# A change to a kernel

A Trainium2 kernel in raw Bass. Each change is traced through the code before it is run; then its result is given, and at the end why.

## The inputs

From the reference program:

~~~python
D_MODEL = 1024
BATCH = 1
SEQ = 512
DEPTH = 2
GRID_W = 64
CTX_LEN = 256
N_MIXERS = 2
N_ATT = (DEPTH + 1) // 2
N_RWKV = DEPTH // 2
HEAD_DIM = 64
ATT_Q_HEADS = D_MODEL // HEAD_DIM
ATT_KV_HEADS = ATT_Q_HEADS // 4
ATT_GROUP = ATT_Q_HEADS // ATT_KV_HEADS
WINDOW = 128
BLOCK = 128
ROPE_BASE = 10000.0
RWKV_HEADS = D_MODEL // HEAD_DIM
DECAY_LORA = 64
ICLR_LORA = 64
GATE_LORA = 128
D_FF = 4 * D_MODEL
NORM_EPS = 1e-6
GN_EPS = 64e-5
NEG_INF = -1e30
F32 = jnp.float32
PLE_DIM = 256
N_EVEN = (DEPTH + 1) // 2
N_ODD = DEPTH // 2
DA_HEADS = 4
DA_HEAD_DIM = 64
DA_V_DIM = 2 * DA_HEAD_DIM
DA_QK_WIDTH = DA_HEADS * 2 * DA_HEAD_DIM
DA_WIDTH = DA_HEADS * DA_V_DIM
HG_HEADS = 4
HG_KDIM = 128
HG_VDIM = 128
HG_KWIDTH = HG_HEADS * HG_KDIM
HG_WIDTH = HG_HEADS * HG_VDIM
HG_CHUNK = 64
DL_HEADS = 16
DL_HEAD_DIM = D_MODEL // DL_HEADS
DL_PAIRS = ((128, 1), (512, 4), (2048, 16))
FFN_DIM = 4 * D_MODEL
ROPE_THETA = 500000.0
ROT_DIM = 64 // 4
ALPHA = (2 * DEPTH) ** 0.25
def setup_inputs(seed=0):
    out = dict(first_inputs(seed))
    for name, value in second_inputs(seed + 1).items():
        if name != "x":
            out[name + "_2"] = value
    return out
def setup_inputs(seed=0):
    import zlib
    import numpy as np
    out = dict(_drawn_inputs(seed))
    spreads = {}
    factors = {'ada_b': 2.792,
     'att_q_gain': 8.0,
     'att_k_gain': 8.0,
     'att_sink': 8.0,
     'rwkv_w1': 5.484,
     'rwkv_w2': 5.829,
     'rwkv_gn_g': 3.213,
     'rwkv_gn_b': 46.947,
     'da_lambda_2': 5.601,
     'da_subln_g_2': 64.0,
     'hg_lb_logits_2': 26.859,
     'hg_norm_g_2': 64.0,
     'ple_norm_g_2': 4.297,
     'ln1_g_2': 4.101,
     'ln1_b_2': 4.279,
     'ln2_g_2': 4.182,
     'ln2_b_2': 4.528}
    for name, (base, spread) in spreads.items():
        noise = np.random.default_rng([zlib.crc32(name.encode()), seed]).standard_normal(out[name].shape)
        drawn = base * np.exp(spread * noise) if base else spread * noise
        out[name] = jnp.asarray(drawn.astype(out[name].dtype))
    for name, factor in factors.items():
        out[name] = (out[name] * factor).astype(out[name].dtype)
    return out
~~~

## The kernel

This version passes the check below. Parts that the changes do not touch are left out, as marked.

~~~python
from contextlib import ExitStack
import math
import numpy as np
import concourse.bass as bass
from concourse import mybir
P = 128
F32 = mybir.dt.float32
F32R = mybir.dt.float32r
ALU = mybir.AluOpType
ACT = mybir.ActivationFunctionType
AX = mybir.AxisListType
MUL, ADD, SUB, MAX, MIN = ALU.mult, ALU.add, ALU.subtract, ALU.max, ALU.min
# ... lines 13 to 24 left out
    at = 0
# ... lines 26 to 40 left out
    def up(self, *key, by=1):
        self.n += by
        assert not self.final or self.value[key] == self.n, (self.name, key)
        self.value[key] = self.n
        return self.sem, by
    def at(self, *key):
        assert not self.final or key in self.value, (self.name, key)
        return self.sem, self.value.get(key, 1)
# ... lines 49 to 112 left out
def program(nc, ins, out_d, scratch):
# ... lines 114 to 119 left out
    def sig(name):
        sigs.append(Sig(ctx, nc, name))
        return sigs[-1]
    def after(e, *done):
        for s in done:
            e.wait_ge(*s.all())
# ... lines 126 to 266 left out
    def ada_add(e, n):
        l, part, pj = n // 24, n % 24 // 4, n % 4
        a = VCOLS[f"adab{l}"][0] + part * 8 + pj * 2
        e.wait_ge(*ad_tr.at(n))
        e.tensor_tensor(ADA[:, l, part, pj * 2:pj * 2 + 2, :],
                        ada_bank(n)[:, 256 + n % 2 * 4:260 + n % 2 * 4].rearrange("p (a b) -> p a b", b=2),
                        VEC[:, a:a + 2].unsqueeze(2).broadcast_to([P, 2, 2]), ADD).then_inc(*ad_dv.up(n))
        if part in (1, 4) and pj == 3:
# ... lines 275 to 277 left out
            e.tensor_scalar(m, ADA[:, l, part, :, :], 1.0, None, ADD).then_inc(*ad_dv.up("one", l, which))
# ... lines 279 to 281 left out
    class Norm:
        def __init__(self, name, st, src, hi, lo, segs, layer, which, banks, order, room=None):
# ... lines 284 to 356 left out
        def parts(self, e, s, x):
            def part(k):
# ... lines 359 to 370 left out
    HALF = [slice(0, 64), slice(64, P)]
    at_mm, at_ac, at_dv, at_po = sig("att_mm"), sig("att_act"), sig("att_dve"), sig("att_pool")
    ASTEP = {n: 8 + n // 3 * 2 + n % 3 - 1 for n in range(24) if n % 3}
    AUNITS = []
# ... lines 375 to 483 left out
    def qkv_act(e):
# ... lines 485 to 511 left out
        for t, (m, s) in enumerate(VTILES):
# ... lines 513 to 519 left out
            if t < 2:
                for g in (2 * t, 2 * t + 1):
                    rows, other = HALF[g % 2], HALF[1 - g % 2]
                    e.activation(KX[g % 2][rows, t, :], KT[rows, t, :], ACT.Copy).then_inc(*at_ac.up("kh", g))
# ... lines 524 to 529 left out
    def queries(e, n):
        g, q0 = AUNITS[n][0], AUNITS[n][1]
        rows = HALF[g % 2]
# ... lines 533 to 536 left out
    def qkv_dve(e):
# ... lines 538 to 566 left out
        for t, (m, s) in enumerate(VTILES):
# ... lines 568 to 571 left out
            if t < 2:
                for g in (2 * t, 2 * t + 1):
                    rows, other = HALF[g % 2], HALF[1 - g % 2]
# ... lines 575 to 578 left out
                    e.tensor_copy(KL[g % 2][other, t, :],
                                  KL[g % 2][rows, t, :].bitcast(F32)).then_inc(*at_dv.up("kl", g))
# ... lines 581 to 618 left out
    def att_pe(e):
        def scores(n):
            g, q0, blocks, nw, mask = AUNITS[n]
# ... lines 622 to 644 left out
        def values(kind, m, j):
            pair = att_pair(3 * m if kind == "main" else 3 * m + 2)
            blocks = AUNITS[pair[1]][2]
# ... lines 648 to 729 left out
    def att_pool(e):
        def low(n):
            g, q0 = AUNITS[n][0], AUNITS[n][1]
            rows, other = HALF[g % 2], HALF[1 - g % 2]
            e.wait_ge(*at_ac.at("qh", n))
            e.tensor_tensor(QS[n % 2][other, :, :], QT[rows, 4 * (g // 2):4 * (g // 2) + 4, q0:q0 + P],
                            QS[n % 2][rows, :, :].bitcast(F32), SUB).then_inc(*at_po.up("ql", n))
# ... lines 737 to 755 left out
    def att_dve(e):
# ... lines 757 to 769 left out
        def maxima(n):
            g, q0, blocks, nw, mask = AUNITS[n]
# ... lines 772 to 811 left out
    class Proj:
# ... lines 813 to 818 left out
        def waited(self, e, s, x):
            def part(k):
# ... lines 821 to 988 left out
    def ada1_tick(which, e, u):
# ... lines 990 to 997 left out
        elif u % 2 == 0:
# ... lines 999 to 1052 left out
    fn_ac, fn_dv = sig("fnorm_act"), sig("fnorm_dve")
    ft_mm, ft_ac, ft_dv = sig("feat_mm"), sig("feat_act"), sig("feat_dve")
    scn_in, lora_in, x_out, la_in = sig("scn_in"), sig("lora_in"), sig("x_saved"), sig("lora_a_in")
    tm_out = [sig(f"tile{i}_stored") for i in range(12)]
    at_in = [sig(f"rates{j}_in") for j in range(3)]
    r_out, bon_out = sig("r_stored"), sig("bonus_stored")
# ... lines 1059 to 1077 left out
    FT_ORDER = [(g, i, s) for g, (_, segs, us) in enumerate(MIXES) for i in range(len(us)) for s in range(len(segs))]
    def ft_bank(g, i, s):
        return B[FT_ORDER.index((g, i, s)) % 4][:, 0:MIXES[g][1][s][1]]
    def hseg(k, s, by=0):
# ... lines 1082 to 1088 left out
        at = MIX_ORDER.index(which)
# ... lines 1090 to 1118 left out
    def feat_pe(e):
        after(e, ad_dv)
# ... lines 1121 to 1126 left out
        def part(g, i, s, k):
# ... lines 1128 to 1134 left out
        def tiles(g, units, segs, between=lambda k: None):
# ... lines 1136 to 1139 left out
            for k in range(8):
                if units[0] == 0:
                    e.wait_ge(*ft_dv.at("mix", g, k))
                for i, s in todo:
                    if k == 0:
                        e.wait_ge(*w_lo.at(FU + MIXES[g][2][i]))
                    x = part(g, i, s, k)
# ... lines 1147 to 1150 left out
                elif last:
                    ft_mm.also("mixed", g, 7)
                between(k)
        def first_four():
            for k in range(8):
                e.wait_ge(*ft_dv.at("mix", GR, k))
                for i in range(4):
                    if k == 0 and i < 2 or k == 4 and i > 1:
                        e.wait_ge(*w_lo.at(FU + i))
                    if i < 2 or k > 4:
                        x = part(GR, i, 0, k)
                    elif k == 4:
                        for j in range(5):
                            x = part(GR, i, 0, j)
                    if k == 7:
                        x.then_inc(*ft_mm.up(*ft_key(GR, i, 0)))
        def side(n):
# ... lines 1168 to 1172 left out
            for s, (o, w, _) in enumerate(BOTH):
# ... lines 1174 to 1176 left out
        def decay(q):
            d, m, (o, n, c) = DECAYS[q]
            rows = slice(64 * d, 64 * d + 64)
# ... lines 1180 to 1184 left out
            elif q == 2:
                e.wait_ge(*ft_ac.at("bonus", 5))
            e.matmul(B[(4, 5, 7)[q % 3]][:, 0:n], W2[rows, m // 4, m % 4 * P:m % 4 * P + P], LR[0][rows, o:o + n],
                     start=True, stop=True).then_inc(*ft_mm.up("dec", q))
        def knorm(m):
            for s, (o, n, _) in enumerate(BOTH):
# ... lines 1191 to 1196 left out
        def rates(m):
            for s, (o, n, _) in enumerate(BOTH):
# ... lines 1199 to 1260 left out
    def feat_act(e):
        after(e, mlp0.mm, mlp0.dv, ad_dv)
# ... lines 1263 to 1273 left out
        def own(k):
            if k > 1:
                e.wait_ge(*ft_dv.at("mix", GR, k - 2))
            elif k == 0:
# ... lines 1278 to 1295 left out
        def lora(x):
            for s, (o, n, c) in enumerate(BOTH):
                e.wait_ge(*ft_mm.at("side", 8 * x + 7))
                rows = slice(0, P) if x else slice(0, 64)
                e.activation(LR[1 - x][rows, o:o + n], B[6 - 2 * x + s][rows, 0:n], (ACT.Copy, ACT.Tanh)[x]).then_inc(
                    *ft_ac.up("lora", x, s))
        def rates(m):
            for s, (o, n, c) in enumerate(BOTH):
# ... lines 1304 to 1307 left out
                elif m == 0:
# ... lines 1309 to 1311 left out
        def key(m):
            for s, (_, n, _) in enumerate(BOTH):
                if m > 1:
                    e.wait_ge(*ft_dv.at("kmod", m - 2, s))
                elif m == 0 and s == 0:
# ... lines 1317 to 1459 left out
    def feat_dve(e):
        after(e, mlp0.mm)
        after(e, n3.mm)
# ... lines 1463 to 1480 left out
        def mx(g, k):
            mu, segs, us = MIXES[g]
            mix_free(e, g, k)
            for s, (o, n, _) in enumerate(segs):
# ... lines 1485 to 1493 left out
        def side(n):
# ... lines 1495 to 1498 left out
            for s, (o, w, _) in enumerate(BOTH):
# ... lines 1500 to 1505 left out
        def floor(m):
            for s, (o, n, _) in enumerate(BOTH):
# ... lines 1508 to 1566 left out
        for j in range(4):
            if j == 0:
                e.wait_ge(*fn_ac.at("r", 1))
            e.tensor_tensor(H[:, 2 * j:2 * j + 2, T + 3:TT + 3], CR[:, 2 * j:2 * j + 2, :],
                            RS[:, T:TT].unsqueeze(1).broadcast_to([P, 2, TC]), MUL).then_inc(*fn_dv.up("mulc", j))
# ... lines 1572 to 1643 left out
    def feat_sp(e):
# ... lines 1645 to 1656 left out
        for m in range(8):
            for s, (o, n, _) in enumerate(BOTH):
# ... lines 1659 to 1715 left out
    IA, IR, IT = scratch["ia"], scratch["ir"], scratch["it"]
# ... lines 1717 to 1733 left out
    EYE = alloc(stW, [P, 16, 16], name="eye")
# ... lines 1735 to 1743 left out
    XA = [alloc(stW, [P, 8, CH], name="xa") for _ in range(2)]
    XT = [[alloc(stW, [P, 8, CH], name="xt") for _ in range(2)] for _ in range(2)]
    QQ = [alloc(stW, [P, 8, CH], name="qq") for _ in range(2)]
    ZZ = [alloc(stW, [P, 8, CH], name="zz") for _ in range(2)]
    SS = [alloc(stW, [P, 8, CH], name="ss") for _ in range(2)]
    YY = [alloc(stW, [P, 8, CH], name="yy") for _ in range(2)]
    IN16 = alloc(stW, [P, 16, 16], name="in16")
    RI = alloc(stW, [P, 16, 16], name="ri")
    RT = alloc(stW, [P, 16, 16], name="rt")
    TP = alloc(stW, [P, 16, 16], name="tp")
# ... lines 1754 to 1760 stand in the diff
    rd_bo, rd_y = sig("bonus_in"), [sig(f"y_in{d}") for d in range(2)]
    sn_a, sn_g, sn_r = sig("blocks_out"), sig("blocks_in"), sig("inverses_out")
    sn_set, sn_tab, sn_zero, x_back = sig("scan_set"), sig("scan_tables"), sig("scan_zeroed"), sig("x_back")
    CHUNKS = [[8, 9, 10, 11] + list(range(8)), [11, 10, 9, 8] + list(range(7, -1, -1))]
    NCH = 12
    MID = CH // 2 - 1
    def is_main(i):
        return i >= 4
    def is_late(i):
        return i >= NCH - 2
    def late_free(e):
        for d in range(2):
            e.wait_ge(*sn_dv[d].at("tilde", NCH - 1))
            e.wait_ge(*sn_mm[d].at("v", NCH - 1, 1))
    def scan_order():
        for i in range(-2, NCH):
            now, new, next_ = i >= 0, i + 2 < NCH, 0 <= i + 1 < NCH
            if new:
# ... lines 1779 to 1782 left out
            if new:
# ... lines 1784 to 1787 left out
            if new:
# ... lines 1789 to 1792 left out
            if next_:
# ... lines 1794 to 1798 left out
            if next_:
                yield "v", (1,), i + 1, 2
            if 0 <= i < NCH - 1:
# ... lines 1802 to 1810 left out
    SPLACE = {tile: n for n, tile in enumerate(TURNS)}
    def sbank(*tile):
        return B[tile[1]] if tile[0] == "y" else B[2 + SPLACE[tile] % 6]
    def sbank_free(e, *tile):
        if tile[0] == "y":
            if tile[2] > 4:
                e.wait_ge(*sn_ac[tile[1]].at("y", tile[2] - 1, 0))
        elif SPLACE[tile] >= 6:
            seg, d, i, k = TURNS[SPLACE[tile] - 6]
            if seg in ("bt", "v", "z", "u"):
                e.wait_ge(*sn_ac[d].at(seg, i, k))
            if seg not in ("bt", "v", "z"):
                e.wait_ge(*sn_dv[d].at(seg, i, k))
    def half(par):
        return slice(64 * par, 64 * par + 64)
    fl = lambda b: b[:, :].rearrange("p (a t) -> p a t", t=CH)
    def scan_start(e):
        after(e, ft_mm, ft_ac, ft_dv, r_out, bon_out, *tm_out)
    def blocks(t):
        return t.rearrange("d a p n -> (d a p) n")[:, 0:16 * CH].rearrange("p (i t) -> p i t", t=CH)[:, :, 0:16]
    def heads(t, d, par):
        return t[d, par].rearrange("(h b) n -> h (b n)", b=4)[:, 0:CH * CH].rearrange("h (s t) -> s h t", t=CH)
    def side(h, d):
        return half(h % 2 ^ d)
    def scan_pe(e):
# ... lines 1836 to 1838 left out
        def g(d, i):
            ar, bk, n2 = AR[d][i % 3], BK[d], 2 if is_main(i) else 1
            e.wait_ge(*sn_dv[d].at("tilde", i))
            e.wait_ge(*sn_ac[d].at("b2", i))
            for hf in range(2):
                for j in range(4):
                    for par in range(2):
                        h, rows = 8 * hf + 2 * j + par, half(par)
                        x = e.matmul(sbank("g", d, i, 2 * hf + par)[:, j * P:j * P + n2 * CH],
                                     bk[rows, h // 2, par:par + 2, :].rearrange("p a t -> p (a t)"),
                                     ar[rows, h // 2, 0:n2, :].rearrange("p a t -> p (a t)"), start=True, stop=True)
                x.then_inc(*sn_mm[d].up("g", i, hf))
        def bt(d, i):
            for j in range(8):
                for par in range(2):
                    x = e.transpose(sbank("bt", d, i, par)[:, j * CH:j * CH + CH],
                                    BK[d][half(par), j, par:par + 2, :].rearrange("p a t -> p (a t)"),
                                    ID[half(par), 64 * par:64 * par + 64])
            x.then_inc(*sn_mm[d].up("bt", i))
        def v(d, i):
            e.wait_ge(*sn_v[d][i % 2].at(i))
            for hf in range(2):
                for j in range(4):
                    x = e.transpose(sbank("v", d, i, hf)[0:64, j * P:j * P + P], VV[d][i % 2][:, 4 * hf + j, :], ID)
                x.then_inc(*sn_mm[d].up("v", i, hf))
        def q(seg, i):
            for d in range(2):
                if seg == "q4":
                    e.wait_ge(*sn_x[d].at("xa", i, 1))
                else:
                    e.wait_ge(*sn_dv[d].at("x4", i, 0))
            for j in range(8):
                for d in range(2):
                    for h in (2 * j, 2 * j + 1):
                        x = e.matmul(sbank(seg, d, i, 0)[side(h, d), j * CH:j * CH + CH],
                                     GG[d][i % 3][half(h % 2), h, 0:CH], XA[d][half(h % 2), j, :], start=True, stop=True)
                    if j == 7:
                        x.then_inc(*sn_mm[d].up(seg, i))
        def x4(i):
            for d in range(2):
                e.wait_ge(*sn_dv[d].at("q4", i, 0))
            for j in range(8):
                for d in range(2):
                    for h in (2 * j, 2 * j + 1):
                        x = e.matmul(sbank("x4", d, i, 0)[half(h % 2), j * CH:j * CH + CH],
                                     XT[d][i % 2][side(h, d), j, :], QQ[d][side(h, d), j, :], start=True, stop=True)
                    if j == 7:
                        x.then_inc(*sn_mm[d].up("x4a", i))
            for d in range(2):
                for h in range(16):
                    rows, col = side(h, d), h // 2 * CH
                    x = e.matmul(sbank("x4", d, i, 1)[rows, col:col + CH], QQ[d][rows, h // 2, :],
                                 XT[d][i % 2][rows, h // 2, :], start=True, stop=True)
                x.then_inc(*sn_mm[d].up("x4", i))
        def x5(i):
            for d in range(2):
                e.wait_ge(*sn_dv[d].at("q5", i, 0))
                e.wait_ge(*sn_dv[d].at("x4", i, 1))
                for h in range(16):
                    rows, col = side(h, d), h // 2 * CH
                    x = e.matmul(sbank("x5", d, i, 0)[rows, col:col + CH], QQ[d][rows, h // 2, :],
                                 XT[d][i % 2][rows, h // 2, :], start=True, stop=True)
                x.then_inc(*sn_mm[d].up("x5", i))
        def z(i):
            for d in range(2):
                e.wait_ge(*sn_ac[d].at("v", i, 1))
            for j in range(8):
                for d in range(2):
                    ar, G, uv, xt = place(d, i)
                    for h in (2 * j, 2 * j + 1):
                        oth = half(1 - h % 2)
# ... lines 1910 to 1913 left out
            for d in range(2):
                e.wait_ge(*(sn_dv[d].at("state", i - 1) if i else sn_set.at("s", d)))
                e.wait_ge(*sn_mm[d].at("zv", i))
            for j in range(8):
                for d in range(2):
                    ar, G, uv, xt = place(d, i)
                    for h in (2 * j, 2 * j + 1):
                        x = e.matmul(sbank("z", d, i, 0)[side(h, d), j * CH:j * CH + CH], ar[half(h % 2), j, 0, :],
                                     SS[d][half(h % 2), j, :], start=False, stop=j == 7)
                    if j == 7:
                        x.then_inc(*sn_mm[d].up("z", i))
        def u(i):
            for d in range(2):
                e.wait_ge(*sn_ac[d].at("z", i, 0))
                e.wait_ge(*sn_dv[d].at("x5", i, 0))
            for j in range(8):
                for d in range(2):
                    ar, G, uv, xt = place(d, i)
                    for h in (2 * j, 2 * j + 1):
                        x = e.matmul(sbank("u", d, i, 0)[half(h % 2), j * CH:j * CH + CH], xt[side(h, d), j, :],
# ... lines 1934 to 1936 left out
        def ys(i):
            for j in range(8):
                for d in range(2):
                    ar, G, uv, xt = place(d, i)
                    for h in (2 * j, 2 * j + 1):
                        x = e.matmul(sbank("y", d, i, 0)[side(h, d), j * CH:j * CH + CH], SS[d][half(h % 2), j, :],
                                     ar[half(h % 2), j, 1, :], start=j == 0, stop=False)
                    if j == 7:
                        x.then_inc(*sn_mm[d].up("ys", i))
        def uready(d, i):
            e.wait_ge(*sn_ac[d].at("u", i, 0))
            e.wait_ge(*sn_dv[d].at("u", i, 0))
        def s(d, i):
            uready(d, i)
            e.wait_ge(*sn_ac[d].at("bt", i, 1))
            for h in range(16):
                x = e.matmul(sbank("s", d, i, 0)[half(h % 2), h // 2 * CH:h // 2 * CH + CH], BT[d][i % 3][:, h, :],
                             UV[d][i % 2][:, h, :], start=True, stop=True)
            x.then_inc(*sn_mm[d].up("s", i))
        def y(d, i):
            if i == NCH - 1:
# ... lines 1958 to 1965 left out
        for seg, ds, i, n in SEGS:
# ... lines 1967 to 1971 left out
            elif seg in both:
# ... lines 1973 to 1977 left out
    def scan_act(e):
        scan_start(e)
        def gates(d, i):
            e.wait_ge(*sn_dv[d].at("f", i))
            if i > 0:
                e.wait_ge(*sn_dv[d].at("tilde", i - 1))
            e.activation(EP[d][:, :, :], EM[d][:, :, :], ACT.Exp, scale=-DECAY).then_inc(*sn_ac[d].up("ep", i))
            e.activation(EM[d][:, :, :], EM[d][:, :, :], ACT.Exp, scale=DECAY).then_inc(*sn_ac[d].up("em", i))
        def b2(d, i):
            e.wait_ge(*sn_dv[d].at("b", i))
            if i > 0:
                e.wait_ge(*sn_mm[d].at("bt", i - 1))
            e.activation(BK[d][:, :, 2, :], BK[d][:, :, 0, :], ACT.Copy).then_inc(*sn_ac[d].up("b2", i))
        def load_decays(d, i):
            if i > 0:
                e.wait_ge(*sn_dv[d].at("tilde", i - 1))
            e.dma_start(LD[d][:, 4 * d, :, :], FE[CHUNKS[d][i], :, 5 * d, :, :]).then_inc(*sn_d[d].up(i, by=16))
        def load(d, i):
            c, first = CHUNKS[d][i], 1 if CHUNKS[d][i] < 8 else 2
            if i > 0:
                e.wait_ge(*sn_dv[d].at("tilde", i - 1))
# ... lines 1999 to 2003 left out
        def z(d, i):
# ... lines 2005 to 2007 left out
            e.activation(ZZ[d][:, :, :], fl(sbank("z", d, i, 0)), ACT.Copy).then_inc(*sn_ac[d].up("z", i, 0))
        def u(d, i):
            e.wait_ge(*sn_mm[d].at("u", i))
            e.activation(UV[d][i % 2][half(0), 0:16:2, :], fl(sbank("u", d, i, 0))[half(0), :, :], ACT.Copy).then_inc(
                *sn_ac[d].up("u", i, 0))
        def y(d, i):
            e.wait_ge(*sn_mm[d].at("y", i))
            if is_late(i):
                late_free(e)
                e.activation(YA[d][:, CHUNKS[d][i], :, :], fl(sbank("y", d, i, 0)), ACT.Copy).then_inc(
                    *sn_ac[d].up("y", i, 0))
                return
            if i > 4:
                e.wait_ge(*sn_y[d].at(i - 1))
            e.activation(YY[d][:, :, :], fl(sbank("y", d, i, 0)), ACT.Copy).then_inc(*sn_ac[d].up("y", i, 0))
        def bt(d, i):
            e.wait_ge(*sn_mm[d].at("bt", i))
            for par in range(2):
                e.activation(BT[d][i % 3][:, par:16:2, :], fl(sbank("bt", d, i, par)), ACT.Copy).then_inc(
                    *sn_ac[d].up("bt", i, par))
        def v(d, i):
            for hf in range(2):
                src = sbank("v", d, i, hf)[0:64, :].rearrange("p (j a c) -> p j a c", j=4, a=2)
                e.wait_ge(*sn_mm[d].at("v", i, hf))
                e.activation(UV[d][i % 2][0:64, 8 * hf + 1:8 * hf + 8:2, :], src[:, :, 1, :], ACT.Copy).then_inc(
                    *sn_ac[d].up("vo", i, hf))
                e.activation(UV[d][i % 2][64:128, 8 * hf:8 * hf + 8:2, :], src[:, :, 0, :], ACT.Copy).then_inc(
                    *sn_ac[d].up("v", i, hf))
        def tables():
# ... lines 2037 to 2040 left out
            e.dma_start(EYE[:, :, :], ins["i16"].rearrange("p (a t) -> p a t", a=16)).then_inc(*sn_tab.up("eye", by=16))
# ... lines 2042 to 2046 left out
        for i in range(-3, NCH):
            new, next_ = 0 <= i + 2 < NCH, i + 3 < NCH
# ... lines 2049 to 2051 left out
            if next_ and i > -3:
                load(0, i + 3)
            if next_:
                gates(0, i + 3)
                gates(1, i + 3)
            if next_ and i > -3:
                load(1, i + 3)
            if new:
                bt(0, i + 2)
                bt(1, i + 2)
            if next_:
                b2(0, i + 3)
            if 0 <= i + 1 < NCH:
# ... lines 2065 to 2068 left out
            if 0 <= i + 3 < NCH:
# ... lines 2070 to 2073 left out
            if 0 <= i + 1 < NCH:
                v(1, i + 1)
            if next_:
                b2(1, i + 3)
            if 0 <= i + 3 < NCH:
                load_v(1, i + 3)
            if i + 4 < NCH:
# ... lines 2081 to 2085 left out
    def scan_dve(e):
# ... lines 2087 to 2095 left out
        def gates(d, i):
# ... lines 2097 to 2099 left out
            if i > 0:
                e.wait_ge(*sn_dv[d].at("tilde", i - 1))
            e.tensor_scalar(F[:, :, 0:1], D[:, :, MID:MID + 1], -1.0, None, MUL).then_inc(*sn_dv[d].up("f0", i))
            e.tensor_tensor(F[:, :, 1:CH + 1], D, D[:, :, MID:MID + 1].broadcast_to([P, 8, CH]), SUB).then_inc(
                *sn_dv[d].up("f", i))
        def tilde(d, i, part):
# ... lines 2106 to 2112 left out
            if part == "keys":
                e.wait_ge(*sn_ac[d].at("em", i))
                e.wait_ge(*sn_ld[d].at(i))
                if i > 0:
                    e.wait_ge(*sn_mm[d].at("bt", i - 1))
                    e.wait_ge(*sn_ac[d].at("b2", i - 1))
                e.tensor_tensor(bk[:, :, 0, :], gb, b, MUL).then_inc(*sn_dv[d].up("b", i))
                e.tensor_tensor(bk[:, :, 1, :], gb, k, MUL).then_inc(*sn_dv[d].up("k", i))
# ... lines 2121 to 2123 left out
            e.tensor_tensor(ar[:, :, 0, :], ga, kk, MUL).then_inc(*sn_dv[d].up("a", i))
            if is_main(i):
                e.tensor_tensor(ar[:, :, 1, :], gr, r, MUL).then_inc(*sn_dv[d].up("r", i))
            first, last = (down[:, :, 0], up[:, :, CH]) if d == 0 else (up[:, :, CH], down[:, :, 0])
            e.tensor_copy(fx[:, 0, :], first).then_inc(*sn_dv[d].up("fx0", i))
            e.tensor_copy(fx[:, 1, :], last).then_inc(*sn_dv[d].up("tilde", i))
        def u(d, i):
            e.wait_ge(*sn_mm[d].at("u", i))
            e.tensor_copy(UV[d][i % 2][half(1), 1:16:2, :], fl(sbank("u", d, i, 0))[half(1), :, :]).then_inc(
                *sn_dv[d].up("u", i, 0))
        def grown(d, i):
            if i:
                e.wait_ge(*sn_dv[d].at("state", i - 1))
            e.tensor_tensor(GS[d][:, :], FX[d][i % 3][:, 1, :], FX[d][(i + 1) % 3][:, 0, :], MUL).then_inc(
                *sn_dv[d].up("gs", i))
        def s(d, i):
            S, g = SS[d], GS[d]
            e.wait_ge(*sn_mm[d].at("s", i))
            if is_main(i):
                e.wait_ge(*sn_mm[d].at("ys", i))
            e.tensor_tensor(S[:, :, :], S[:, :, :], fl(sbank("s", d, i, 0)), ADD).then_inc(*sn_dv[d].up("s", i, 0))
            e.wait_ge(*sn_dv[d].at("gs", i))
            e.wait_ge(*sn_dv[d].at("s", i, 0))
            e.tensor_tensor(S[:, :, :], S[:, :, :], g[:, :].unsqueeze(2).broadcast_to([P, 8, CH]), MUL).then_inc(
                *sn_dv[d].up("state", i))
        def g(d, i):
# ... lines 2150 to 2156 stand in the diff
                e.wait_ge(*sn_mm[d].at("g", i, hf))
                for par in range(2):
                    h0 = 8 * hf + par
                    e.tensor_tensor(GG[d][i % 3][:, h0:h0 + 7:2, 0:n2],
# ... lines 2161 to 2166 stand in the diff
                e.wait_ge(*sn_mm[d].at("x5", i - 1))
            if seg == "q5":
                e.wait_ge(*sn_mm[d].at("x4", i))
            lev = int(seg[1]) - 4
            e.tensor_tensor(QQ[d][:, :, :], fl(sbank(seg, d, i, 0)), ML[:, 1 - d, lev:lev + 1, :].broadcast_to([P, 8, CH]),
                            MUL).then_inc(*sn_dv[d].up(seg, i, 0))
        def x4(i):
            for d in range(2):
                e.wait_ge(*sn_mm[d].at("x4a", i))
                e.tensor_tensor(XA[d][:, :, :], XA[d][:, :, :], fl(sbank("x4", d, i, 0)), ADD).then_inc(
                    *sn_dv[d].up("x4", i, 0))
            for d in range(2):
                xt = XT[d][i % 2]
                e.wait_ge(*sn_mm[d].at("x4", i))
                e.tensor_tensor(xt[:, :, :], xt[:, :, :], fl(sbank("x4", d, i, 1)), ADD).then_inc(*sn_dv[d].up("x4", i, 1))
        def x5(d, i):
            e.wait_ge(*sn_mm[d].at("x5", i))
            e.tensor_tensor(XT[d][i % 2][:, :, :], XT[d][i % 2][:, :, :], fl(sbank("x5", d, i, 0)), ADD).then_inc(
                *sn_dv[d].up("x5", i, 0))
        for i in range(-3, NCH):
            now, new, next_ = i >= 0, 0 <= i + 2 < NCH, i + 3 < NCH
            if i == -2:
                e.wait_ge(*sn_tab.all())
            if new:
                g(0, i + 2)
            if 0 <= i < NCH - 1:
                grown(0, i)
                grown(1, i)
            if next_:
                gates(0, i + 3)
            if now:
                q(0, i, "q4")
                q(1, i, "q4")
            if next_:
# ... lines 2201 to 2206 stand in the diff
                q(1, i, "q5")
            if next_:
                tilde(0, i + 3, "keys")
            if now:
                x5(0, i)
                x5(1, i)
            if next_:
                tilde(0, i + 3, "queries")
            if now:
                u(0, i)
                u(1, i)
            if next_:
                tilde(1, i + 3, "keys")
                tilde(1, i + 3, "queries")
            if 0 <= i < NCH - 1:
                s(0, i)
                s(1, i)
# ... lines 2224 to 2233 stand in the diff
            alone(e, sn_po)
            e.tensor_tensor(RI[64:128, :, :], IN16[64:128, :, :], EYE[64:128, :, :], ADD).then_inc(*sn_po.up("r1", i))
            for j in range(1, 15):
                n = 15 - j
                alone(e, sn_po)
                e.tensor_tensor(TP[:, 0:n, 0:j], RI[:, j + 1:16, j:j + 1].broadcast_to([P, n, j]),
                                RI[:, j:j + 1, 0:j].broadcast_to([P, n, j]), MUL).then_inc(*sn_po.up("tp", i, j))
                alone(e, sn_po)
                e.tensor_tensor(RI[:, j + 1:16, 0:j], RI[:, j + 1:16, 0:j], TP[:, 0:n, 0:j], ADD).then_inc(
                    *sn_po.up("ri", i, j))
            alone(e, sn_po)
            e.tensor_copy(RT[:, :, :], RI[:, :, :].rearrange("p a b -> p b a")).then_inc(*sn_po.up("rt", i))
    def scan_sp(e):
        scan_start(e)
        e.wait_ge(*sn_set.at("zero"))
        for n, t in enumerate((IR, IT)):
# ... lines 2250 to 2268 stand in the diff
            for d in range(2):
                if i > 1:
                    e.wait_ge(*sn_mm[d].at("u", i - 2))
                for par in range(2):
                    e.dma_start(XT[d][i % 2][side(par, d), :, :], heads((IT, IR)[d], d, par)).then_inc(
# ... lines 2274 to 2303 stand in the diff
                e.dma_start(BO[:, :, :], BON).then_inc(*rd_bo.up("bonus", by=16))
                for d, c in enumerate((0, 2)):
                    e.wait_ge(*sn_y[d].at(i - 1))
                    e.dma_start(YA[d][:, c:c + 6, :, :], YS[d, c:c + 6].rearrange("c p (a t) -> p c a t", t=CH)).then_inc(
                        *rd_y[d].up("y", by=16))
            if is_main(i) and not is_late(i):
                for d in range(2):
                    e.wait_ge(*sn_ac[d].at("y", i, 0))
                    e.dma_start(YS[d, CHUNKS[d][i]].rearrange("p (a t) -> p a t", t=CH), YY[d][:, :, :]).then_inc(
                        *sn_y[d].up(i, by=16))
# ... lines 2314 to 2320 left out
    stS.close()
    rd_mm, rd_ac, rd_dv, rd_po = [sig("read_" + x) for x in ("mm", "act", "dve", "pool")]
    raw_read[PIDX["g2"]] = (rd_mm, ("gate", 15))
    unit_done["wor"] = rd_mm
    v3 = lambda z: z[:, :].rearrange("p (c t) -> p c t", t=CH)
    def cbank(n):
        return B[(n + 2) % 3]
    def vbank(n):
        return B[3 + n % 2]
    def gbank(n):
        return B[5 + n % 3]
    def scan_end(e):
        after(e, *sn_mm, *sn_ac, *sn_dv, sn_po, *sn_y, *sn_x)
    def read_sp(e):
        scan_end(e)
        sp_panels(e, PIDX["wor", 1])
        e.dma_start(X[:, :, :], XSAVE).then_inc(*x_back.up("x", by=16))
    def read_pool(e):
        e.wait_ge(*rd_bo.at("bonus"))
        e.tensor_tensor(BO[:, :, :], BO[:, :, :], vec("gnb", 0, 8).unsqueeze(2).broadcast_to([P, 8, T]),
                        ADD).then_inc(*rd_po.up("bias"))
        for n in range(17):
            if n < 16:
                a = TA[n % 6]
                e.wait_ge(*rd_dv.at("norm", n))
# ... lines 2346 to 2462 left out
    class LayerNorm:
        def __init__(self, name, Q, A, M, R, g, b, hi, lo):
            self.mm, self.ac, self.dv = sig(name + "_sum"), sig(name + "_act"), sig(name + "_dve")
# ... lines 2466 to 2519 left out
        def parts(self, e, s, x):
            def part(k):
                e.wait_ge(*self.dv.at("lo", k))
                return x(k)
            return part
    class Parts:
# ... lines 2526 to 2533 left out
        def parts(self, e, s, x):
            def part(k):
                e.wait_ge(*self.dv.at("x", k))
                return x(k)
            return part
    class Ffn:
        def __init__(self, l, dv):
# ... lines 2541 to 2559 left out
            self.ein, self.mm, self.ac, self.dv = [sig(f"ple{l}_{x}") for x in ("in", "mm", "act", "dve")]
# ... lines 2561 to 2718 left out
    RQ = [ECS[:, 0, :], ECS[:, 1, :], EMK[:, :, :].rearrange("p a b -> p (a b)"), alloc(stE, [P, T], name="rt")[:, :]]
# ... lines 2720 to 2726 left out
    ev_in, ev_mm, ev_ac, ev_dv = [sig("even_" + x) for x in ("in", "mm", "act", "dve")]
    da_mm, da_ac, da_dv = [sig("diff_" + x) for x in ("mm", "act", "dve")]
    ev_po = sig("even_pool")
    hg_in, hg_mm, hg_ac, hg_dv = [sig("hgrn_" + x) for x in ("in", "mm", "act", "dve")]
# ... lines 2731 to 2739 left out
    def ev_bank_read(e, t):
        if t == 12:
            e.wait_ge(*ev_dv.at("v", 11))
        elif t == 13:
            e.wait_ge(*ev_ac.at("lam"))
        elif t == 24:
            e.wait_ge(*ev_dv.at("tile", 22))
        elif t == 27:
            e.wait_ge(*ev_dv.at("v", 25))
        elif t > 24:
            e.wait_ge(*ev_ac.at("tile", t - 1))
        elif t > 11:
            e.wait_ge(*ev_ac.at("tile", t - 2))
        elif t > 3:
# ... lines 2754 to 2772 left out
    def ev_vtr(e, t):
# ... lines 2774 to 2776 left out
        elif t == 24:
            e.wait_ge(*ev_dv.at("tile", 23))
        elif t == 21:
            e.wait_ge(*da_dv.at("o", 15))
        elif t != 8:
# ... lines 2782 to 2811 left out
    def even_pe(e):
# ... lines 2813 to 2831 left out
        def scores(n):
            h, qb = DUNITS[n]
            nk = qb * P + P
            for c in range(2):
                t = 2 * n + c
                rows = slice(64 * c, 64 * c + 64)
                if t > 3:
                    e.wait_ge(*da_dv.at("score", t - 4))
                e.matmul(B[t % 4][:, 0:nk], Q4[rows, h, qb * P:qb * P + P], K4[rows, h, 0:nk], start=True,
# ... lines 2841 to 2884 left out
        def head(h, s):
# ... lines 2886 to 2907 left out
            elif 2 <= s < 10:
                c = s - 2
                rows = slice(64 * (c % 2), 64 * (c % 2) + 64)
                v = VA[rows, c // 2, h * P:h * P + P]
                if c < 7:
                    hbank_read(e, h, "s", c)
                    e.wait_ge(*hg_ac.at("kst", h, 0))
                    e.matmul(hbank(h, "s", c)[:, 0:P], KST[x_][rows, c // 2, :], v, start=True, stop=True).then_inc(
# ... lines 2916 to 2919 left out
                e.matmul(b[:, 0:CH], v, AAS[x_][c // 2 % 2][rows, :], start=True, stop=False)
# ... lines 2921 to 2926 left out
            elif s == 11:
# ... lines 2928 to 2934 left out
        after(e, hg_ac, hg_dv)
        pj_evo.pe(e)
    def even_act(e):
        after(e, mlp1.mm, mlp1.dv)
# ... lines 2939 to 2974 left out
        def head(h, s):
# ... lines 2976 to 2986 left out
            elif s == 1:
# ... lines 2988 to 2990 left out
            elif s < 10:
# ... lines 2992 to 2995 left out
            elif s == 10:
# ... lines 2997 to 3011 left out
        def gates(t):
            e.wait_ge(*ev_mm.at("unit", EU + t))
            e.wait_ge(*ev_mm.at("vtr", t - 2))
            e.activation(VT2[t % 2][:, :], ev_bank(t)[:, :], ACT.Exp, scale=-1.0).then_inc(*ev_ac.up("sig", t))
# ... lines 3016 to 3078 left out
        after(e, hg_dv, hg_mm, hg_ac)
        ffn0.load(e)
        pj_evo.act(e)
    def even_dve(e):
# ... lines 3083 to 3188 left out
        def gates(t):
            g = VT2[t % 2][:, :]
            e.wait_ge(*ev_ac.at("sig", t))
# ... lines 3192 to 3332 left out
    def odd_pe(e):
# ... lines 3334 to 3349 left out
        def scores(n, half):
# ... lines 3351 to 3355 left out
            for i in (2 * half, 2 * half + 1):
                rows = slice(64 * (i % 2), 64 * (i % 2) + 64)
# ... lines 3358 to 3773 left out
def kernel(**inputs):
# ... lines 3775 to 3783 left out
    scratch = {
        "fe": nc.dram_tensor("s_fe", (12, P, 7, 8, CH), dt, kind="Internal").ap(),
        "at": nc.dram_tensor("s_at", (8, P, TT), dt, kind="Internal").ap(),
        "bon": nc.dram_tensor("s_bon", (P, 8, T), dt, kind="Internal").ap(),
        "xs": nc.dram_tensor("s_xs", (P, 8, T), dt, kind="Internal").ap(),
        "ia": nc.dram_tensor("s_ia", (2, 2, 32, 1040), dt, kind="Internal").ap(),
        "ir": nc.dram_tensor("s_ir", (2, 2, 32, 1040), dt, kind="Internal").ap(),
        "it": nc.dram_tensor("s_it", (2, 2, 32, 1040), dt, kind="Internal").ap(),
        "ys": nc.dram_tensor("s_ys", (2, 8, P, 8 * CH), dt, kind="Internal").ap(),
# ... lines 3793 to 3799 left out
~~~

## The check

Each version is built for the chip and then run in the instruction-level simulator with its race detector on. The run must end, and the outputs must be finite and agree with the reference within bounds. A version can fail by a data race, a semaphore race, a deadlock, NaN or inf, wrong values, a read of memory that it has not written, or a refusal by the build. The simulator fills memory that was never written with NaN and refuses most reads of bytes that still belong to an earlier tile. The race detector takes semaphore waits and drains, with what follows from them, as order. Queue order serves between TensorE's matmuls and transposes, except in the row-tile case below; on another engine it does not order a compute instruction's write after an earlier compute instruction's read, whatever the distance. It also counts as data races, when nothing orders them, two engines on one PSUM bank and 32-partition quadrant, reads included; two matmuls from different row tiles of one tiling mode into one bank and quadrant; and two Pool instructions in which different Q7 cores both read or both write the same 16 partitions, the cores being counted from each operand's start partition. A wait on an engine's compute instruction covers its earlier compute instructions. Most reads of SBUF or PSUM bytes last written under another tensor's name are refused, padding included.

## Change 1, to the kernel above

~~~diff
--- before.py
+++ after.py
@@ -1754,7 +1754,8 @@
     ZERO = GX[2][:, :, :].rearrange("p h n -> p (h n)")[:, 0:1040]
     stW.close()
     sn_mm, sn_ac, sn_dv = [[sig(f"scan_{x}{d}") for d in range(2)] for x in ("mm", "act", "dve")]
-    sn_po = sig("scan_pool")
+    sn_po, sn_iv = sig("scan_pool"), sig("scan_first_inverse")
+    sn_g0, sn_a0 = [[sig(f"first_blocks_{x}{d}") for d in range(2)] for x in ("in", "out")]
     sn_ld, sn_y, sn_x = [[sig(f"scan_{x}{d}") for d in range(2)] for x in ("in", "y_stored", "inv_in")]
     sn_v = [[sig(f"scan_v{d}_{j}") for j in range(2)] for d in range(2)]
     sn_d = [sig(f"scan_decays_in{d}") for d in range(2)]
@@ -2150,7 +2151,10 @@
             n2 = P if is_main(i) else CH
             if i > 2:
                 chunk_done(e, d, i - 3)
-                e.wait_ge(*sn_a.at("out", i - 3))
+                if i > 3:
+                    e.wait_ge(*sn_a.at("out", i - 3))
+                else:
+                    e.wait_ge(*sn_a0[d].at("out"))
             elif i == 2:
                 e.wait_ge(*sn_zero.all())
             for hf in range(2):
@@ -2161,6 +2165,21 @@
                                     sbank("g", d, i, 2 * hf + par)[:, :].rearrange("p (j n) -> p j n", j=4)[:, :, 0:n2],
                                     MG[:, d:d + 1, 0:n2].broadcast_to([P, 4, n2]), MUL).then_inc(
                                         *sn_dv[d].up("g", i, 2 * hf + par))
+        def first_inverse():
+            for d, x in enumerate((IN16[0:64, :, :].rearrange("p a b -> p b a"), IN16[64:128, :, :])):
+                rows = half(d)
+                e.wait_ge(*sn_g0[d].at("in"))
+                e.tensor_tensor(RI[rows, :, :], x, EYE[rows, :, :], ADD).then_inc(*sn_iv.up("r", d))
+            for j in range(1, 15):
+                n = 15 - j
+                e.wait_ge(*(sn_iv.at("ri", j - 1) if j > 1 else sn_iv.at("r", 1)))
+                e.tensor_tensor(TP[:, 0:n, 0:j], RI[:, j + 1:16, j:j + 1].broadcast_to([P, n, j]),
+                                RI[:, j:j + 1, 0:j].broadcast_to([P, n, j]), MUL).then_inc(*sn_iv.up("tp", j))
+                e.wait_ge(*sn_iv.at("tp", j))
+                e.tensor_tensor(RI[:, j + 1:16, 0:j], RI[:, j + 1:16, 0:j], TP[:, 0:n, 0:j], ADD).then_inc(
+                    *sn_iv.up("ri", j))
+            e.wait_ge(*sn_iv.at("ri", 14))
+            e.tensor_copy(RT[:, :, :], RI[:, :, :].rearrange("p a b -> p b a")).then_inc(*sn_iv.up("rt"))
         def q(d, i, seg):
             e.wait_ge(*sn_mm[d].at(seg, i))
             if seg == "q4" and i > 0:
@@ -2201,6 +2220,8 @@
                 gates(1, i + 3)
             if new:
                 g(1, i + 2)
+            if i == -1:
+                first_inverse()
             if now:
                 x4(i)
                 q(0, i, "q5")
@@ -2224,10 +2245,9 @@
     def scan_pool(e):
         scan_start(e)
         e.wait_ge(*sn_tab.all())
-        for i in range(NCH):
+        for i in range(1, NCH):
             e.wait_ge(*sn_g.at(i))
-            if i > 0:
-                e.wait_ge(*sn_r.at("it", i - 1))
+            e.wait_ge(*sn_r.at("it", i - 1))
             alone(e, sn_po)
             e.tensor_tensor(RI[0:64, :, :], IN16[0:64, :, :].rearrange("p a b -> p b a"), EYE[0:64, :, :], ADD).then_inc(
                 *sn_po.up("r0", i))
@@ -2250,19 +2270,22 @@
             e.dma_start(t.rearrange("d a p n -> (d a p) n"), ZERO[:, :]).then_inc(*sn_zero.up(n, by=16))
         def blocks_out(d, i):
             e.wait_ge(*sn_dv[d].at("g", i, 3))
-            if i > 0:
+            if i > 1:
                 e.wait_ge(*sn_g.at(i - 1))
+            elif i == 1:
+                e.wait_ge(*sn_g0[d].at("in"))
             for par in range(2):
                 e.dma_start(heads(IA, d, par), GG[d][i % 3][half(par), par:16:2, 0:CH]).then_inc(
-                    *sn_a.up(*(("out", i) if d and par else ("part", i, d, par)), by=16))
+                    *(sn_a.up(*(("out", i) if d and par else ("part", i, d, par)), by=16) if i else
+                      sn_a0[d].up("out" if par else "part", by=16)))
         def inverses(i):
-            e.wait_ge(*sn_po.at("ri", i, 14))
+            e.wait_ge(*(sn_po.at("ri", i, 14) if i else sn_iv.at("ri", 14)))
             e.wait_ge(*sn_zero.all())
             for d in range(2):
                 if i > 0:
                     e.wait_ge(*sn_x[d].at("xa", i - 1, 1))
             e.dma_start(blocks(IR), RI[:, :, :]).then_inc(*sn_r.up("ir", i, by=16))
-            e.wait_ge(*sn_po.at("rt", i))
+            e.wait_ge(*(sn_po.at("rt", i) if i else sn_iv.at("rt")))
             e.dma_start(blocks(IT), RT[:, :, :]).then_inc(*sn_r.up("it", i, by=16))
         def loaded_t(i):
             e.wait_ge(*sn_r.at("it", i))
@@ -2274,30 +2297,39 @@
                         *sn_x[d].up("xt", i, par, by=16))
         def loaded_a(i):
             for d in range(2):
+                e.wait_ge(*sn_r.at(("ir", "it")[d], i))
                 if i > 0:
                     e.wait_ge(*sn_mm[d].at("q5", i - 1))
                     e.wait_ge(*sn_dv[d].at("x4", i - 1, 0))
                 for par in range(2):
                     e.dma_start(XA[d][half(par), :, :], heads((IR, IT)[d], d, par)).then_inc(
                         *sn_x[d].up("xa", i, par, by=16))
+        def first_gather(d):
+            e.wait_ge(*sn_a0[d].at("out"))
+            e.dma_start(IN16[half(d), :, :], blocks(IA)[half(d), :, :]).then_inc(*sn_g0[d].up("in", by=16))
         def gather(i):
             e.wait_ge(*sn_a.at("out", i))
-            if i > 0:
-                e.wait_ge(*sn_po.at("r1", i - 1))
+            e.wait_ge(*(sn_po.at("r1", i - 1) if i > 1 else sn_iv.at("r", 1)))
             e.dma_start(IN16[:, :, :], blocks(IA)).then_inc(*sn_g.up(i, by=16))
         for i in range(-3, NCH):
             new, next_ = 0 <= i + 2 < NCH, 0 <= i + 1 < NCH
             if new:
                 blocks_out(0, i + 2)
-            if next_:
+            if next_ and i >= 0:
                 inverses(i + 1)
             if new:
                 blocks_out(1, i + 2)
+            if i == -2:
+                first_gather(0)
+                first_gather(1)
+            if i == -1:
+                inverses(0)
+                loaded_a(0)
             if next_:
                 loaded_t(i + 1)
-            if new:
+            if new and i > -2:
                 gather(i + 2)
-            if next_:
+            if next_ and i >= 0:
                 loaded_a(i + 1)
             if i == NCH - 2:
                 late_free(e)
~~~

### Trace

1. The diff, hunk by hunk.
 - Signals: adds `sn_iv`, `sn_g0[d]` and `sn_a0[d]`.
 - DVE `g`: at i=3 the GG slot release becomes `sn_a0[d].at("out")`.
 - DVE `first_inverse`: writes RI, TP and RT from IN16 and EYE.
 - DVE loop: calls it at i=-1.
 - Pool loop: starts at 1 and waits on `sn_r` "it" without a condition.
 - SP `blocks_out`/`inverses`: chunk 0 uses the new signals.
 - SP `loaded_a`: gains a wait on `sn_r` "ir" or "it".
 - SP `first_gather`: new, per half of IN16.
 - SP loop: at i=-1 runs `inverses(0)`, `loaded_a(0)`, then `loaded_t(0)`.

2. Chunk 0 blocks. `blocks_out(d,0)` makes two DMAs on `sn_a0[d]`: "part" reaches 16 and "out" reaches 32. `first_gather(d)` waits for 32, the full count of both. `blocks(IA)` merges (d a p) to 128 rows, so `half(d)` is exactly the d part. Row h,b of the block view reaches offset 3*1040+15*64+15 = 4095, inside the 4096 elements that `heads` wrote. Every gathered byte is written.

3. GG reuse. `g(d,3)` writes `GG[d][0]`, which was read only by `blocks_out(d,0)`. `sn_a0[d]` at 32 covers both of those reads. For i=4 and up, `sn_a.at("out", i-3)` starts at "out",1, worth 64, since four DMAs of chunk 1 are the first on `sn_a`. `blocks_out(d,1)` overwrites half d of IA after `sn_g0[d]` "in". That closes the write after read.

4. DVE inverse. EYE arrives under `sn_tab`, awaited at i=-2 through `sn_tab.all()`, one trip before `first_inverse`. RI rows 0-63 take `r` 0 (value 1) and rows 64-127 take `r` 1 (value 2). For j=1, TP waits on "r",1. Each "ri" waits on its own "tp", each next "tp" waits on the last "ri", and the copy to RT waits on "ri",14. For j=14, n=1: `RI[:, 15:16, 0:14]`, in bounds. The same-engine read-after-write that the Trainium skill (VectorE page) calls unsafe without a semaphore has one at each step. Operands are SBUF, with equal start partitions.

5. Handover to Pool. Could Pool at i=1 overwrite RI or TP while DVE still uses them? Pool waits on `sn_r` "it",0 = 32, the total of both stores. The IT store was issued after `sn_iv` "rt", the last DVE instruction of the inverse. RI, TP and RT are all free then. IN16: `gather(1)` waits on `sn_iv.at("r",1)`, value 2, so both DVE reads precede it.

6. Cycle check. SP at i=-2 needs `g` of chunk 0, which DVE does at i=-2. DVE `first_inverse` at i=-1 needs the two `first_gather` DMAs, issued at SP i=-2. SP at i=-1 needs `g` of chunk 1, which DVE issues before `first_inverse`, and `sn_g0` "in". The queue orders agree, so nothing circles.

7. SP at i=-1, `inverses(0)`. It waits on `sn_iv` "ri",14 and `sn_zero`, issues `blocks(IR)` with `sn_r` +16, waits on "rt", then issues `blocks(IT)` with +16. Nothing between them waits for the IR store: "rt" is a DVE copy. Both stores can be in flight on one semaphore, with values "ir"=16 and "it"=32.

8. Then `loaded_a(0)`, d=0: `e.wait_ge(*sn_r.at(("ir", "it")[d], i))` is `sn_r` ≥ 16. Which increments can meet 16? Those of the IR store, those of the IT store, or a mix. The Trainium skill's DMA page says completion is not FIFO per issuing engine, and that two DMAs in flight on one semaphore can satisfy a wait before the earlier has landed. After the wait, XA[0] is loaded from IR, possibly not yet stored. In later trips `loaded_t(i)` waits on "it" first, so the 16 is already passed in full there. At i=-1 `loaded_a(0)` comes before `loaded_t(0)`, so no such cover exists. This is a wait that different increments can meet.

9. `sn_x` values after the reorder. At chunk 0, `loaded_a(0)` ups "xa",0,0 = 16 and "xa",0,1 = 32; `loaded_t(0)` then ups "xt" to 48 and 64. In later chunks "xt" comes first and "xa",i,1 is the total, 64(i+1). PE `q("q4",0)` now waits on `sn_x[d]` ≥ 32 while four DMAs, XA and XT, may be in flight. The XT increments can help meet 32: a second wait of the same kind.

10. Who waits for XT at chunk 0? PE `x4(0)` waits on `sn_dv` "q4",0,0 only and reads `XT[d][0]`. DVE `q4` waits on PE `q4`, which waits on 32. DVE `x4` updates `xt` after `sn_mm` "x4". None of the printed waits asks for 64. So the XT load is also unordered with its first read, a data race that follows even if DMAs on one queue were taken as FIFO. It stands later in the run than step 8, at PE's first `x4`.

11. The remaining places. For i=1, `inverses(1)` waits on `sn_x` "xa",0,1 = 32, which likewise no longer vouches for the XT DMAs reading IT before IT is rewritten. A second IT store also needs `sn_po` "rt",1. This weaker wait comes from the same reorder.

12. Weighing. Steps 2 to 6 close. Step 8 is met first: SP's wait for 16 on `sn_r`, with two unordered DMA stores that both feed it. Step 9 repeats it on `sn_x`, and step 10 adds an unordered XT read later. The ambiguity of the wait exists on every schedule, since nothing separates the two stores. The forecast is a semaphore race, with a data race on XT as the runner-up.

Verdict before the run: it fails with a semaphore race (chance of passing: 4 in 100).

### Result

The version failed with a semaphore race.

~~~text
SemaphoreRace: SP (I-37608) waits for semaphore $193 inverses_out >= 16, which can be met by SP (I-37604) (incremented it to 16) and also by SP (I-37606) (incremented it to 32): on hardware the wait may pass after either.
~~~

## Trying a fix

Step 8: I-37608 is `loaded_a(0)`'s wait for `inverses_out` 16; I-37604 and I-37606 are the IR and IT stores. Steps 9 to 11 share the early `loaded_a(0)`. Loading XT first and dropping the partial wait leaves every wait on a full total.

~~~diff
--- before.py
+++ after.py
@@ -2298,5 +2298,4 @@
         def loaded_a(i):
             for d in range(2):
-                e.wait_ge(*sn_r.at(("ir", "it")[d], i))
                 if i > 0:
                     e.wait_ge(*sn_mm[d].at("q5", i - 1))
@@ -2325,7 +2324,8 @@
             if i == -1:
                 inverses(0)
-                loaded_a(0)
             if next_:
                 loaded_t(i + 1)
+            if i == -1:
+                loaded_a(0)
             if new and i > -2:
                 gather(i + 2)
~~~

`loaded_t(0)` waits for 32 on `sn_r`, so both stores have landed before any load. On `sn_x` the XT loads now take 16 and 32, the XA loads 48 and 64, so `"xa", 0, 1` again stands for all four, for PE and for `inverses(1)`. `loaded_a(0)` still precedes `gather(1)`, and no wait is added that could close a circle. The remaining risk is a second fault in the DVE inverse or its handover, or in left-out lines. Chance of passing: 86 in 100.

The patched version passed the check.

The pass confirms the two edits together; neither was tested alone, and the version was not run on a chip. It is a cure: both stores land before any load, and `"xa", 0, 1` counts all four again. It gives up the XA loads' place ahead of XT. The fix text's "every wait on a full total" holds for `sn_r` and `sn_x` in the printed lines, not everywhere: `sn_iv.at("r", 1)` still asks for 2 of 31. That wait is safe, since the first "tp" waits for the same 2, so every later increment is ordered after the two that it counts.

## Why change 1 failed

Among equal DMA increments, as these of 16 are, and where no earlier wait of the same engine already covers them in full, one that a wait does not count is safe only when it is ordered after the wait or after the increments that the wait counted; the second store was ordered after neither. The Trainium skill's DMA page gives the basis, as step 8 recounts. Before the change, `loaded_t(0)` ran first, and its wait for "it" covered both stores.

On a chip. `XA[0]` could be loaded from IR before the store landed. Not run.

The trace in hindsight. Step 8 decided it, with the reported wait, value and stores. Step 5's "`gather(1)` waits on `sn_iv.at("r",1)`, value 2, so both DVE reads precede it" holds. Steps 9 and 10 named further faults: `q("q4",0)` waiting for 32 while "xt" DMAs add to the same semaphore, and no printed wait for 64 before `x4(0)` reads XT. In the patched version that same wait asks for 64, which answers both, and step 11's rewrite of IT follows a wait for 64 too. The failing run reported only step 8's fault, and no run showed the others. Step 10's absence claim speaks of printed waits, since some lines of the scan are left out.

Step 3 has one false clause: `GG[d][0]` was not "read only by `blocks_out(d,0)`", since PE's `q(seg, i)` reads `GG[d][i % 3]` in its matmuls as well. The wait on `sn_a0[d]` covers only the two block stores; PE's reads likely rest on `chunk_done(e, d, i - 3)`, which the change keeps and whose body is not printed. The slip does not touch the verdict.

To carry over. When a change reorders DMAs or adds a wait for part of a semaphore's count, check that each increment that the wait does not count is ordered after the wait or after the increments that it counts, or that an earlier wait of the same engine for the full total already covers them all.
